# A change to a kernel

A Trainium2 kernel in Tile. Each change is traced through the code before it is run; then its result is given, and at the end why.

## The inputs

From the reference program:

~~~python
D_MODEL = 1024
BATCH = 1
SEQ = 1024
DEPTH = 2
N_MIXERS = 2
N_MLSTM_LAYERS = (DEPTH + N_MIXERS - 1) // N_MIXERS
N_ATTN_LAYERS = DEPTH // N_MIXERS
MLSTM_HEADS = 4
MLSTM_QK_DIM = D_MODEL // (2 * MLSTM_HEADS)
MLSTM_V_DIM = D_MODEL // MLSTM_HEADS
MLSTM_CHUNK = 128
MLSTM_N_GATES = 4 * MLSTM_HEADS
MLSTM_IN_WIDTH = 2 * MLSTM_HEADS * MLSTM_QK_DIM + 2 * D_MODEL + MLSTM_N_GATES
FGATE_BIAS_LO = 3.0
FGATE_BIAS_HI = 6.0
ATTN_HEAD_DIM = 64
ATTN_Q_HEADS = D_MODEL // ATTN_HEAD_DIM
ATTN_KV_HEADS = 4
ATTN_GROUP = ATTN_Q_HEADS // ATTN_KV_HEADS
WINDOW = 128
ATTN_BLOCK = 128
ATTN_IN_WIDTH = (ATTN_Q_HEADS + 2 * ATTN_KV_HEADS) * ATTN_HEAD_DIM
ROPE_THETA = 10000.0
D_FF = -(-(8 * D_MODEL) // (3 * 256)) * 256
EPS = 1e-6
kernel_name = "bidir_mlstm_swa_hybrid_trunk"
_drawn_inputs = setup_inputs
def setup_inputs(seed: int = 0) -> dict:
    key = jax.random.key(seed)
    ks = jax.random.split(key, 16)
    f32 = jnp.float32
    def w(k, shape, fan_in):
        return jax.random.normal(k, shape, f32) * (fan_in ** -0.5)
    x = jax.random.normal(ks[0], (BATCH, SEQ, D_MODEL), f32)
    positions = jnp.broadcast_to(jnp.arange(SEQ, dtype=jnp.int32), (BATCH, SEQ))
    norm_mix_w = 1.0 + 0.02 * jax.random.normal(ks[1], (DEPTH, D_MODEL), f32)
    norm_ffn_w = 1.0 + 0.02 * jax.random.normal(ks[2], (DEPTH, D_MODEL), f32)
    norm_final_w = 1.0 + 0.02 * jax.random.normal(ks[3], (D_MODEL,), f32)
    mlstm_w_in = w(ks[4], (N_MLSTM_LAYERS, D_MODEL, MLSTM_IN_WIDTH), D_MODEL)
    fbias = jnp.linspace(FGATE_BIAS_LO, FGATE_BIAS_HI, MLSTM_HEADS, dtype=f32)
    base = jnp.stack([jnp.zeros_like(fbias), fbias, jnp.zeros_like(fbias), fbias], axis=0)
    mlstm_b_gate = (base[None] + 0.1 * jax.random.normal(ks[5], (N_MLSTM_LAYERS, 4, MLSTM_HEADS), f32)
                    ).reshape(N_MLSTM_LAYERS, MLSTM_N_GATES)
    mlstm_norm_w = 1.0 + 0.02 * jax.random.normal(ks[6], (N_MLSTM_LAYERS, D_MODEL), f32)
    mlstm_w_out = w(ks[7], (N_MLSTM_LAYERS, D_MODEL, D_MODEL), D_MODEL)
    attn_w_in = w(ks[8], (N_ATTN_LAYERS, D_MODEL, ATTN_IN_WIDTH), D_MODEL)
    attn_sink = 0.5 * jax.random.normal(ks[9], (N_ATTN_LAYERS, ATTN_Q_HEADS), f32)
    attn_w_out = w(ks[10], (N_ATTN_LAYERS, ATTN_Q_HEADS * ATTN_HEAD_DIM, D_MODEL), ATTN_Q_HEADS * ATTN_HEAD_DIM)
    ffn_w_in = w(ks[11], (DEPTH, D_MODEL, 2 * D_FF), D_MODEL)
    ffn_w_out = w(ks[12], (DEPTH, D_FF, D_MODEL), D_FF)
    return {"x": x, "positions": positions, "norm_mix_w": norm_mix_w, "norm_ffn_w": norm_ffn_w,
            "norm_final_w": norm_final_w, "mlstm_w_in": mlstm_w_in, "mlstm_b_gate": mlstm_b_gate,
            "mlstm_norm_w": mlstm_norm_w, "mlstm_w_out": mlstm_w_out, "attn_w_in": attn_w_in,
            "attn_sink": attn_sink, "attn_w_out": attn_w_out, "ffn_w_in": ffn_w_in,
            "ffn_w_out": ffn_w_out}
def setup_inputs(seed=0):
    import zlib
    import numpy as np
    out = dict(_drawn_inputs(seed))
    spreads = {}
    factors = {'norm_ffn_w': 2.905,
     'norm_final_w': 8.987,
     'mlstm_norm_w': 4.691,
     'attn_sink': 64.0,
     'attn_w_in': 2.725,
     'attn_w_out': 2.731}
    for name, (base, spread) in spreads.items():
        noise = np.random.default_rng([zlib.crc32(name.encode()), seed]).standard_normal(out[name].shape)
        drawn = base * np.exp(spread * noise) if base else spread * noise
        out[name] = __import__('jax').numpy.asarray(drawn.astype(out[name].dtype))
    for name, factor in factors.items():
        out[name] = (out[name] * factor).astype(out[name].dtype)
    return out
~~~

## The kernel

This version passes the check below. Parts that the changes do not touch are left out, as marked.

~~~python
import math
from contextlib import ExitStack, contextmanager
from fractions import Fraction
import numpy as np
import concourse.bass as bass
import concourse.tile as tile
from concourse import mybir
from concourse._compat import with_exitstack
from concourse.masks import make_identity
F32 = mybir.dt.float32
F32R = mybir.dt.float32r
I32 = mybir.dt.int32
AF = mybir.ActivationFunctionType
ALU = mybir.AluOpType
PSUM = bass.MemoryType.PSUM
DRAM = bass.MemoryType.DRAM
P = 128
S = 1024
D = 1024
KT = D // P
HALF = 512
NH = 4
DV = 256
VX = DV + 2
NC = 8
DFF = 2816
NF = DFF // P
EPS = 1e-6
NEG = -3.0e38
SLAB = 2 * S
N_SLABS = 21
FF_CHUNKS = ((0, 5), (5, 10), (10, 16), (16, 22))
NQ = 20
MAGIC = 12582912.0
TWO_PI = 6.283185307179586
def _pieces(n, bits):
    rest = Fraction("6.28318530717958647692528676655900576839433879875021164194988918461563281257")
    out = []
    for _ in range(n):
        step = Fraction(2) ** (math.floor(math.log2(float(rest))) - bits + 1)
        q = (rest / step).__floor__() * step
        out.append(float(q))
        rest -= q
    return out
def weave(main, fill=()):
    n = 0
    for i, m in enumerate(main):
        m()
        while n < len(fill) * (i + 1) // len(main):
            fill[n]()
            n += 1
def three(pairs):
    return [(l[a], r[b]) for a, b in ((0, 0), (0, 1), (1, 0)) for l, r in pairs]
class Trunk:
    def __init__(self, ctx, tc, h):
        self.tc, self.nc, self.h = tc, tc.nc, h
        self.n = 0
        pool = lambda name, bufs: ctx.enter_context(tc.tile_pool(name=name, bufs=bufs))
        self.const = pool("const", 1)
        self.wp = pool("wp", 2)
        self.sl = pool("sl", N_SLABS)
        dram = ctx.enter_context(tc.tile_pool(name="keep", bufs=1, space=DRAM))
        self.ykeep = [dram.tile([P, SLAB], F32, name=f"ykeep{i}") for i in range(6)]
        self.gkeep = dram.tile([4, NH, S], F32, name="gkeep")
        self.xkeep = dram.tile([P, KT, S], F32, name="xkeep")
        self.rkeep = dram.tile([4, 64, P], F32, name="rkeep")
        self.bounce = [dram.tile([4, 4, 32, S], F32, name=f"bounce{i}") for i in range(5)]
        self.pending = None
        self.cut_tiles = []
        self.tiles = self.feed(self.sources())
    def nm(self, s):
        self.n += 1
        return f"{s}_{self.n}"
    @contextmanager
    def phase(self, name, n_t2, banks):
        tc = self.tc
        with tc.tile_pool(name=name, bufs=2) as tmp:
            with tc.tile_pool(name=name + "p", bufs=2, space=PSUM) as ps:
                self.tmp, self.n_t2, self.ps, self.banks = tmp, n_t2, ps, banks
                yield
    def slab(self, dtype=F32):
        return self.sl.tile([P, SLAB], dtype, name=self.nm("slab"), tag="slab")
    def t(self, shape, dtype, tag, bufs):
        return self.tmp.tile(shape, dtype, name=self.nm(tag), tag=tag, bufs=bufs)
    def t2(self, dtype=F32):
        return self.t([P, HALF], dtype, "t2", self.n_t2)
    def bank(self, tag):
        return self.ps.tile([P, HALF], F32, name=self.nm(tag), tag=tag, bufs=self.banks[tag])
    def setup(self):
        nc, c = self.nc, self.const
        self.nw = c.tile([P, 6, KT], F32, name="nw")
        nc.sync.dma_start(self.nw, self.h["norms"])
        next(self.tiles)
        self.ident = c.tile([P, P], F32, name="ident")
        make_identity(nc, self.ident)
        self.ones_r = c.tile([P, P], F32R, name="ones")
        self.ones = self.ones_r.bitcast(F32)
        nc.vector.memset(self.ones, 1.0)
        self.mhalf = c.tile([P, NC], F32, name="mhalf")
        nc.vector.memset(self.mhalf, -0.5)
    def sources(self):
        h = self.h
        out = [(h["m_gate"], P)]
        out += [(h["m_in"][u], D) for u in range(3 * NH)]
        out += [(h["m_out"][u], D) for u in range(4)]
        ffn = [[], []]
        for i in range(2):
            for f0, f1 in FF_CHUNKS:
                ffn[i] += [(h["ffn_in"][i, f], D) for f in range(f0, f1)]
                ffn[i] += [(h["ffn_out"][i, dp, :, 2 * f0 * P:2 * f1 * P], (f1 - f0) * P) for dp in range(KT // 2)]
        att = [(h["a_in"][u], D) for u in range(6)] + [(h["a_out"][u], D) for u in range(4)]
        return out + ffn[0] + att + ffn[1]
    def feed(self, srcs):
        def load(i):
            raw = self.slab()
            self.nc.sync.dma_start(raw[:, :srcs[i][0].shape[-1]], srcs[i][0])
            return raw
        nxt = load(0)
        yield
        for i, (src, cols) in enumerate(srcs):
            raw, n = nxt, src.shape[-1]
            for o in range(0, n, cols):
                if o + cols == n and i + 1 < len(srcs):
                    nxt = load(i + 1)
                yield raw[:, o:o + cols], cols
    def cut(self, dst=None, fast=False):
        nc = self.nc
        r, n = next(self.tiles)
        if dst is None:
            hi = self.wp.tile([P, D], F32R, name=self.nm("wh"), tag="wh", bufs=2)
            lo = self.wp.tile([P, D], F32R, name=self.nm("wl"), tag="wl", bufs=2)
        else:
            hi, lo = dst[:, :n], dst[:, n:2 * n]
        m = n // 2 if fast else n
        for o in range(0, n, m):
            c = slice(o, o + m)
            nc.scalar.activation(hi[:, c], r[:, c], AF.Copy)
            (nc.vector if fast else nc.gpsimd).tensor_tensor(lo[:, c], r[:, c], hi[:, c].bitcast(F32), op=ALU.subtract)
        return hi, lo
    def w(self, fast=False):
        return self.cut_tiles.pop() if self.cut_tiles else self.cut(fast=fast)
    def ahead(self):
        if not self.cut_tiles:
            self.cut_tiles.append(self.cut())
    def split(self, hi, lo, src, eng=None):
        self.nc.scalar.activation(hi, src, AF.Copy)
        (eng or self.nc.vector).tensor_tensor(lo, src, hi.bitcast(F32), op=ALU.subtract)
    def split_scaled(self, hi, lo, src, scale):
        self.nc.scalar.activation(hi, src, AF.Copy, scale=scale)
        self.nc.vector.scalar_tensor_tensor(
            lo, src, scale, hi.bitcast(F32), op0=ALU.mult, op1=ALU.subtract
        )
    def mm3(self, out, pairs, start=True, stop=True):
        jobs = three(pairs)
        for i, (l, r) in enumerate(jobs):
            self.nc.tensor.matmul(
                out, lhsT=l, rhs=r,
                start=start and i == 0, stop=stop and i == len(jobs) - 1,
            )
    def product(self, pairs, done, n, rows=P, cols=HALF, bank="mm"):
        st = {}
        def part(i):
            if i == 0:
                p = pairs()
                st["ps"] = self.bank(bank)[:rows, :cols]
                st["jobs"] = three(p[:-1]) + three(p[-1:])
            jobs = st["jobs"]
            for j in range(len(jobs) * i // n, len(jobs) * (i + 1) // n):
                l, r = jobs[j]
                self.nc.tensor.matmul(st["ps"], lhsT=l, rhs=r, start=j == 0, stop=j == len(jobs) - 1)
            if i == n - 1:
                done(st["ps"])
        return [lambda i=i: part(i) for i in range(n)]
    def load_x(self, src):
        self.x = [self.slab() for _ in range(4)]
        for half in range(2):
            o = slice(half * HALF, (half + 1) * HALF)
            for j in range(4):
                self.nc.sync.dma_start(
                    self.x[j].rearrange("p (k t) -> p k t", k=2)[:, :, o], src[:, 2 * j:2 * j + 2, o]
                )
    def xv(self, d, half):
        o = (d % 2) * S + half * HALF
        return self.x[d // 2][:, o:o + HALF]
    def xt(self, d, t, n):
        o = (d % 2) * S + t
        return self.x[d // 2][:, o:o + n]
    def norm_begin(self, which, final=False):
        self.which = which
        self.seen = [0, 0]
        self.final = final
        self.R = self.const.tile([P, S], F32, name=self.nm("R"), tag="R", bufs=1)
        self.rcol = self.const.tile([P, NC], F32, name=self.nm("rcol"), tag="rcol", bufs=1)
        if not final:
            self.hn = [[self.slab(F32R) for _ in range(4)] for _ in range(2)]
    def hnv(self, k, half):
        o = (k % 2) * S + half * HALF
        return self.hn[0][k // 2][:, o:o + HALF], self.hn[1][k // 2][:, o:o + HALF]
    def norm_split(self, d, half):
        self.split_scaled(*self.hnv(d, half), self.xv(d, half), self.nw[:, self.which, d:d + 1])
    def norm_square(self, d, half):
        nc = self.nc
        x, acc = self.xv(d, half), self.Rv(half)
        n = self.seen[half]
        self.seen[half] += 1
        if n == 0:
            nc.scalar.activation(acc, x, AF.Square)
            return
        sq = self.t2()
        nc.scalar.activation(sq, x, AF.Square)
        eng = nc.vector if n == KT - 1 else nc.gpsimd
        eng.tensor_tensor(acc, acc, sq, op=ALU.add)
    def norm_direct(self, half):
        nc = self.nc
        V, G = nc.vector, nc.gpsimd
        a, b = (self.slab() for _ in range(2))
        for d in range(KT):
            x = self.xv(d, half)
            sq = (b if d % 2 else a)[:, d // 2 * HALF:(d // 2 + 1) * HALF]
            if half and d < 6:
                nc.scalar.activation(sq, x, AF.Square)
            else:
                G.tensor_tensor(sq, x, x, op=ALU.mult)
        V.tensor_tensor(a[:, :S], a[:, :S], b[:, :S], op=ALU.add)
        G.tensor_tensor(a[:, S:], a[:, S:], b[:, S:], op=ALU.add)
        yield
        V.tensor_tensor(a[:, :S], a[:, :S], a[:, S:], op=ALU.add)
        V.tensor_tensor(self.Rv(half), a[:, :HALF], a[:, HALF:S], op=ALU.add)
        yield
    def norm_add(self, d, half):
        self.norm_split(d, half)
        self.norm_square(d, half)
    def rsqrt(self, out, ss, n, tag, w):
        nc = self.nc
        v = self.t([P, w], F32, tag + "v", 2)
        g = self.t([P, w], F32, tag + "g", 2)
        nc.vector.tensor_scalar(v, ss, 1.0 / n, EPS, op0=ALU.mult, op1=ALU.add)
        nc.gpsimd.tensor_tensor(out, v, self.mhalf[:, :w], op=ALU.pow)
        for _ in range(2):
            nc.vector.scalar_tensor_tensor(g, out, -0.5, out, op0=ALU.mult, op1=ALU.mult)
            nc.vector.tensor_tensor(g, g, v, op=ALU.mult)
            nc.vector.scalar_tensor_tensor(out, g, 1.5, out, op0=ALU.add, op1=ALU.mult)
    def norm_sums(self, half):
        nc = self.nc
        pss = self.bank("mx")
        acc = self.Rv(half)
        for j in range(4):
            nc.tensor.matmul(
                pss[:, j:j + 1], lhsT=acc[:, j * P:(j + 1) * P], rhs=self.ones[:, 0:1], start=True, stop=True
            )
        self.rsqrt(self.rcol[:, half * 4:half * 4 + 4], pss[:, 0:4], D, "n", 4)
# ... lines 252 to 266 left out
    def norm_rows(self, half):
        self.spread(half * HALF, HALF)
# ... lines 269 to 282 left out
    def last_sums(self, t, n):
        nc = self.nc
        pss = self.bank("mx")
        m, c = n // P, t // P
        for j in range(m):
            o = slice(t + j * P, t + (j + 1) * P)
            nc.tensor.matmul(pss[:, j:j + 1], lhsT=self.R[:, o], rhs=self.ones[:, 0:1], start=True, stop=False)
            nc.tensor.matmul(
                pss[:, j:j + 1], lhsT=self.sq[:, j * P:(j + 1) * P], rhs=self.ones[:, 0:1], start=False, stop=True
            )
        self.rsqrt(self.rcol[:, c:c + m], pss[:, :m], D, "n", m)
    def last_out(self, t, n):
# ... lines 295 to 305 left out
        R = self.R[:, t:t + n]
# ... lines 307 to 312 left out
    def norm_end(self):
        sums = lambda: [self.norm_sums(half) for half in range(2)]
        rows = lambda: [self.norm_rows(half) for half in range(2)]
        self.pending = [sums, rows]
    def settle(self):
        if self.pending:
            self.pending.pop(0)()
    def Rv(self, half):
        return self.R[:, half * HALF:(half + 1) * HALF]
    def dense_pairs(self, w, half, m=P):
        hi, lo = w
        return [((hi[:, k * m:(k + 1) * m], lo[:, k * m:(k + 1) * m]), self.hnv(k, half)) for k in range(KT)]
    def dense(self, w, half, m=P, bank="mm"):
        box = []
        for f in self.product(lambda: self.dense_pairs(w, half, m), box.append, 1, rows=m, bank=bank):
            f()
        return box[0]
    def v_parts(self, done):
        st = {}
        def part(c, j, n, i):
# ... lines 333 to 342 left out
            jobs = three(pairs)
            for a in range(len(jobs) * i // n, len(jobs) * (i + 1) // n):
                l, r = jobs[a]
                self.nc.tensor.matmul(
                    st[c], lhsT=l, rhs=r, start=j == 0 and a == 0, stop=j == 1 and a == len(jobs) - 1
                )
            if j == 1 and i == n - 1:
# ... lines 350 to 352 left out
    def ffn(self, i, which, final=False, between=None, spill=None):
        nc = self.nc
        def gate(f, half, pg, pu, ht):
            s = self.t2()
            nc.vector.tensor_tensor(s, pg, self.Rv(half), op=ALU.mult)
            nc.scalar.activation(s, s, AF.Silu)
            nc.gpsimd.tensor_tensor(s, s, self.Rv(half), op=ALU.mult)
            nc.vector.tensor_tensor(s, s, pu, op=ALU.mult)
            o = half * HALF
            self.split(ht[:, o:o + HALF], ht[:, S + o:S + o + HALF], s)
        for ci, (f0, f1) in enumerate(FF_CHUNKS):
            last = ci == len(FF_CHUNKS) - 1
            nk = f1 - f0
            hs = []
# ... lines 367 to 399 left out
                def tokens(d, t, n):
                    po = self.bank("mm")[:, :n]
                    w = ws[d]
                    self.mm3(po, [
                        (
                            (w[0][:, k * P:(k + 1) * P], w[1][:, k * P:(k + 1) * P]),
                            (hs[k][:, t:t + n], hs[k][:, S + t:S + t + n]),
                        )
                        for k in range(nk)
                    ])
                    self.last_add(d, t, n, po)
# ... lines 411 to 452 left out
            def done(po):
                x = self.xv(d, half)
                nc.vector.tensor_tensor(x, x, po, op=ALU.add)
                if last:
                    self.norm_add(d, half)
            return self.product(pairs, done, 6)
        return sum((piece(d, half) for d in range(KT) for half in range(2)), [])
    def take_back(self, kept, y):
        raw = self.slab()
        self.nc.sync.dma_start(raw, kept)
        def part(half, j):
            if j == 0:
                y.append(self.slab(F32R))
            t, o = y[half], j * HALF
            self.split(
                t[:, o:o + HALF], t[:, S + o:S + o + HALF],
                raw[:, j * S + half * HALF:j * S + (half + 1) * HALF], self.nc.vector if j else self.nc.gpsimd,
            )
        return [lambda half=half, j=j: part(half, j) for half in range(2) for j in range(2)]
    def gates(self):
        nc, h, c = self.nc, self.h, self.rows_pool
        V, A, T = nc.vector, nc.scalar, nc.tensor
        w = self.w()
        bg = c.tile([16, 1], F32, name="bg")
        A.dma_start(bg, h["bgate"])
        rows = self.rows_pool.tile([P, SLAB], F32R, name="rows")
        nc.gpsimd.memset(rows.bitcast(F32), 0.0)
        E = self.t2()[:, :P]
# ... lines 481 to 486 left out
        self.sel = c.tile([P, P], F32R, name="sel")
        V.tensor_copy(self.sel, E)
        gr = self.slab()
        Q = 64
# ... lines 491 to 506 left out
        yield
        V.scalar_tensor_tensor(a, F, -1.0, F, op0=ALU.mult, op1=ALU.max)
        A.activation(e, a, AF.Exp, scale=-1.0)
        V.tensor_scalar(a, e, 2.0, None, op0=ALU.add)
# ... lines 511 to 519 left out
        def scan(out, d0, d1, op0, op1):
            V.tensor_tensor_scan(out[0:32], d0[0:32], d1[0:32], NEG if op1 == ALU.max else 0.0, op0=op0, op1=op1)
            V.tensor_tensor_scan(
                out[32:Q][:, ::-1], d0[32:Q][:, ::-1], d1[32:Q][:, ::-1],
                NEG if op1 == ALU.max else 0.0, op0=op0, op1=op1,
            )
        scan(b, self.ones[:Q], F, ALU.mult, ALU.add)
        u = tl[:Q, 10 * P:13 * P].rearrange("p (j l) -> p j l", l=P)
        V.tensor_tensor(u[:, 0], I, b, op=ALU.subtract)
        cm = z
        scan(cm, self.ones[:Q], u[:, 0], ALU.mult, ALU.max)
        sm = c.tile([Q, 6], F32, name="msmall")
        bl, cl, am, mp, ml, nml = (sm[:, j:j + 1] for j in range(6))
# ... lines 533 to 543 left out
        for k in range(2 * NH):
            f = slice(k * NC, (k + 1) * NC)
            d0, d1, o = (row[:, j * Q:(j + 1) * Q][:, f] for j in range(3))
            if k >= NH:
                d0, d1, o = d0[:, ::-1], d1[:, ::-1], o[:, ::-1]
            V.tensor_tensor_scan(o, d0, d1, 0.0, op0=ALU.add, op1=ALU.max)
        r3 = lambda j: row[:, j * Q:(j + 1) * Q].rearrange("p (k c) -> p k c", c=NC)
        V.tensor_copy(r3(3)[:, :NH, 1:NC], r3(2)[:, :NH, 0:NC - 1])
# ... lines 552 to 555 left out
        V.tensor_copy(mp, pm[:Q, 0:1])
        V.tensor_tensor(ml, mp, cl, op=ALU.max)
        V.tensor_scalar(nml, ml, -1.0, None, op0=ALU.mult)
        V.tensor_scalar(M, cm, mp, None, op0=ALU.max)
        rw = self.slab(F32R)[:Q, :4 * P].rearrange("p (j l) -> p j l", l=P)
        A.activation(rw[:, 0], M, AF.Copy, scale=-1.0)
# ... lines 562 to 580 left out
        self.col = c.tile([P, 3, Q], F32, name="col")
# ... lines 582 to 587 left out
        self.sp = c.tile([P, Q], F32, name="sp")
        V.tensor_copy(self.sp, pd[:, :Q])
    def cidx(self, c, d, hh):
        return 32 * d + hh * NC + c
    def m_in(self, hh, t):
        nc, h = self.nc, self.h
        V, A = nc.vector, nc.scalar
# ... lines 595 to 597 left out
            def pairs():
                if w == 0 and half == 0:
                    t["qk" if unit == 0 else "so"] = self.slab()
                if half == 0:
                    st["w"] = self.w()
                else:
                    self.ahead()
                return self.dense_pairs(st["w"], half)
            def done(ps):
                if unit == 0 and w == 0:
                    V.scalar_tensor_tensor(
                        dst(), ps, 128.0 ** -0.5, self.Rv(half), op0=ALU.mult, op1=ALU.mult
                    )
                else:
                    V.tensor_tensor(dst(), ps, self.Rv(half), op=ALU.mult)
                if unit:
                    A.activation(dst(), dst(), AF.Sigmoid)
            return self.product(pairs, done, 8)
        def value(c, ps):
            if c == 0:
                vx = t["vx"] = [
                    self.sl.tile([P, NC, VX], F32R, name=self.nm("vx"), tag="slab") for _ in range(2)
                ]
                for i, val in ((0, 1.0), (1, 0.0)):
                    V.memset(vx[i][:, :, DV:DV + 1].bitcast(F32), val)
                    V.memset(vx[i][:, :, DV + 1:VX].bitcast(F32), 0.0)
            vx = t["vx"]
            self.split_scaled(vx[0][:, c, :DV], vx[1][:, c, :DV], ps, self.rcol[:, c:c + 1])
        fs = sum((feature(u, w, half) for u in range(2) for w in range(2) for half in range(2)), [])
        return fs, self.v_parts(value)
    def m_mix(self, hh, st, keep):
        nc = self.nc
        V, A, G, T = nc.vector, nc.scalar, nc.gpsimd, nc.tensor
# ... lines 631 to 695 left out
        def part(t, d, cc):
            o = d * HALF + cc * P
            return t[:, o:o + P], t[:, S + o:S + o + P]
# ... lines 699 to 717 left out
        def step(s, d):
# ... lines 719 to 729 left out
            V.scalar_tensor_tensor(
                dn, pn[:, DV:DV + 1], -1.0, self.col[:, 2, self.cidx(c, d, hh):self.cidx(c, d, hh) + 1], op0=ALU.mult, op1=ALU.max
            )
            V.tensor_tensor(dn, dn, pn[:, DV:DV + 1], op=ALU.max)
            V.reciprocal(dn, dn)
            if s < 4:
# ... lines 736 to 742 left out
        def scale():
            st["rs"] = self.t([P, NC], F32, "rs", 2)
            self.rsqrt(st["rs"], st["ss"], DV, "m", NC)
# ... lines 746 to 779 left out
    def mlstm(self):
        nc, h = self.nc, self.h
        with ExitStack() as es:
            self.rows_pool = es.enter_context(self.tc.tile_pool(name="rows", bufs=1))
# ... lines 784 to 829 left out
    def rope_tables(self):
        nc = self.nc
        V, A = nc.vector, nc.scalar
# ... lines 833 to 837 left out
        invf = self.const.tile([P, 1], F32, name="invf")
# ... lines 839 to 857 left out
        lim = 3.1415925
        V.tensor_scalar(kl, r, lim, -lim, op0=ALU.min, op1=ALU.max)
        A.activation(self.sin, kl, AF.Sin)
        V.tensor_scalar(r1, r, 1.5707963267948966, None, op0=ALU.add)
        V.tensor_scalar(kh, r1, 3.141592653589793, -TWO_PI, op0=ALU.is_gt, op1=ALU.mult)
        V.tensor_tensor(r1, r1, kh, op=ALU.add)
        V.tensor_scalar(r1, r1, lim, -lim, op0=ALU.min, op1=ALU.max)
        A.activation(self.cos, r1, AF.Sin)
    def rope_in(self, u, scale, pre=None):
        nc = self.nc
        V, G = nc.vector, nc.gpsimd
        st = {"late": []}
        def first(half, p1):
            t = st[half] = self.slab()
            a, b, c, d = (t[:, j * HALF:(j + 1) * HALF] for j in range(4))
            o = half * HALF
            V.tensor_tensor(a, p1, self.cos[:, o:o + HALF], op=ALU.mult)
            V.tensor_tensor(d, p1, self.sin[:, o:o + HALF], op=ALU.mult)
        def second(half, p2):
            t = st[half]
            a, b, c, d = (t[:, j * HALF:(j + 1) * HALF] for j in range(4))
            o = half * HALF
            V.tensor_tensor(b, p2, self.sin[:, o:o + HALF], op=ALU.mult)
            V.tensor_tensor(c, p2, self.cos[:, o:o + HALF], op=ALU.mult)
            G.tensor_tensor(a, a, b, op=ALU.subtract)
            G.tensor_tensor(c, c, d, op=ALU.add)
            sp = self.slab(F32R)
            for j, src in ((0, a), (1, c)):
                hi, lo = (sp[:, (j + i) * HALF:(j + i + 1) * HALF] for i in (0, 2))
                if scale is None:
                    self.split(hi, lo, src)
                else:
                    self.split_scaled(hi, lo, src, scale)
            for q in range(4):
                nc.sync.dma_start(
                    self.bounce[u][:, q, :, o:o + HALF],
                    sp[:, q * HALF:(q + 1) * HALF].bitcast(F32),
                )
        def dense(w, half):
            def pairs():
                if half == 0:
                    st["w"] = self.w()
                else:
                    self.ahead()
                if pre and w == 0 and half == 1:
                    self.settle()
                if pre and w == 1 and half == 0:
                    self.settle()
                    pre()
                    for i, p in enumerate(st["late"]):
                        first(i, p)
                return self.dense_pairs(st["w"], half)
            def done(ps):
                if w:
                    second(half, ps)
                elif pre:
                    st["late"].append(ps)
                else:
                    first(half, ps)
            return self.product(pairs, done, 12)
        return sum((dense(w, half) for w in range(2) for half in range(2)), [])
    def load_q(self, g):
        self.qst[g] = [self.slab(F32R) for _ in range(2)]
        for i, t in enumerate(self.qst[g]):
            self.nc.sync.dma_start(
                t.bitcast(F32).rearrange("p (h s) -> p h s", h=2),
                self.bounce[1 + g][2 * i:2 * i + 2].rearrange("h q r s -> (q r) h s"),
            )
    def load_k(self, g):
        t = self.ks[g] = self.slab(F32R)
        for i in range(2):
            self.nc.sync.dma_start(
                t[64 * i:64 * i + 64].bitcast(F32).rearrange("p (a s) -> p a s", a=2),
                self.bounce[0][g].rearrange("(a j) r s -> (j r) a s", a=2),
            )
    def attn_values(self):
        def value(c, ps):
            if c == 0:
                self.vt = [
                    self.slab(F32R).rearrange("p (c g a e) -> p c g a e", c=NC, g=2, a=2) for _ in range(2)
                ]
            for j in range(2):
                src = ps[:, j * P:(j + 1) * P].rearrange("p (g e) -> p g e", g=2)
                v = self.vt[j]
                self.split_scaled(v[:, c, :, 0], v[:, c, :, 1], src, self.rcol[:, c:c + 1])
        return self.v_parts(value)
    @staticmethod
    def band(b):
        k0, k1 = max(b - 1, 0), min(b + 2, NC)
        return k0, k1 - k0
    def attn_soft(self, g, b, st):
        nc = self.nc
        V, A, G, T = nc.vector, nc.scalar, nc.gpsimd, nc.tensor
        k0, nk = self.band(b)
        n = nk * P
        m0 = (k0 - (b - 1)) * P
        def head(hd):
            if hd == 0:
                st["e"] = self.t([P, 4, 3 * P], F32, "e", 3)
                st["m"] = [self.t([P, 4], F32, "sm" + x, 3) for x in "mde"]
            e, (mx, dn, ek) = st["e"], st["m"]
            qst, kk = self.qst[g], self.ks[g]
            ps = self.bank("sc")
            lq = qst[hd // 2][:, (hd % 2) * S + b * P:(hd % 2) * S + (b + 1) * P]
            for j in range(2):
                T.matmul(
                    ps[:, :n], lhsT=lq, rhs=kk[:, j * S + k0 * P:j * S + (k0 + nk) * P],
                    start=j == 0, stop=j == 1,
                )
            c, s = slice(hd, hd + 1), slice(4 * g + hd, 4 * g + hd + 1)
            V.tensor_tensor_reduce(
                out=e[:, hd, :n], in0=ps[:, :n], in1=self.mask[:, m0:m0 + n], scale=1.0, scalar=self.nsink[:, s],
                op0=ALU.add, op1=ALU.min, accum_out=mx[:, c],
            )
            A.activation(e[:, hd, :n], e[:, hd, :n], AF.Exp, bias=mx[:, c], scale=-1.0, accum_out=dn[:, c])
            A.activation(ek[:, c], mx[:, c], AF.Exp, bias=self.sink[:, s])
        def scale(j):
            e, (mx, dn, ek) = st["e"], st["m"]
            d = dn[:, j:j + 2]
            V.tensor_tensor(d, d, ek[:, j:j + 2], op=ALU.add)
            V.reciprocal(d, d)
            G.tensor_tensor(
                e[:, j:j + 2, :n], e[:, j:j + 2, :n], d.unsqueeze(2).broadcast_to([P, 2, n]), op=ALU.mult,
            )
        return [lambda hd=hd: head(hd) for hd in range(4)], [lambda j=j: scale(j) for j in (0, 2)]
    def attn_tr(self, g, b, st):
        k0, nk = self.band(b)
        def block(t):
            pt = self.bank("tp")
            for i, hd in enumerate((0, 2, 1, 3)):
                self.nc.tensor.transpose(pt[:, i * P:(i + 1) * P], st["e"][:, hd, t * P:(t + 1) * P], self.ident)
            hi, lo = self.t2(F32R), self.t2(F32R)
            self.split(hi, lo, pt)
            st.setdefault("p", []).append((hi, lo))
        return [lambda t=t: block(t) for t in range(nk)]
    def attn_pv(self, g, b, st):
        nc = self.nc
        V, A, G = nc.vector, nc.scalar, nc.gpsimd
        pts = st["p"]
        vt = self.vt[g // 2][:, :, g % 2].rearrange("p c a e -> p c (a e)")
        k0, nk = self.band(b)
        po = self.bank("mx")
        for i in range(2 * nk):
            nc.tensor.matmul(
                po, lhsT=vt[:, k0 + i % nk, :], rhs=pts[i % nk][i // nk], start=i == 0, stop=i == 2 * nk - 1
            )
        t = self.R[:64, :HALF]
        A.activation(t, po[64:128], AF.Copy)
        o = self.R[:, HALF + b % 2 * 256:HALF + b % 2 * 256 + 256]
        for par in range(2):
            V.tensor_tensor(
                o[par * 64:par * 64 + 64], po[0:64, par * 256:par * 256 + 256], t[:, par * 256:par * 256 + 256],
                op=ALU.add,
            )
        o2 = o.rearrange("p (j t) -> p j t", j=2)
        if g < 2:
            keep = self.ykeep[3 + g].rearrange("p (j t) -> p j t", j=2)
            nc.sync.dma_start(keep[:, :, b * P:(b + 1) * P], o2)
        else:
            c = (b % 4) * P
            if c == 0:
                self.y23[g - 2].append(self.slab(F32R))
            yy = self.y23[g - 2][b // 4].rearrange("p (a j t) -> p a j t", a=2, j=2)
            self.split(yy[:, 0, :, c:c + P], yy[:, 1, :, c:c + P], o2, G)
    def attn_setup(self):
        nc = self.nc
        V, G = nc.vector, nc.gpsimd
        mask = self.mask = self.const.tile([P, 3 * P], F32, name="mask")
        G.memset(mask, 0.0)
        G.affine_select(
            out=mask[:, 0:P], in_=mask[:, 0:P], pattern=[[1, P]], compare_op=ALU.is_ge,
            fill=-NEG, base=0, channel_multiplier=-1,
        )
        G.affine_select(
            out=mask[:, 2 * P:], in_=mask[:, 2 * P:], pattern=[[-1, P]], compare_op=ALU.is_ge,
            fill=-NEG, base=0, channel_multiplier=1,
        )
        self.sink = self.const.tile([P, 16], F32, name="sink")
        nc.sync.dma_start(self.sink, self.h["sink"])
        self.nsink = self.const.tile([P, 16], F32, name="nsink")
        V.tensor_scalar(self.nsink, self.sink, -1.0, None, op0=ALU.mult)
    def attn(self):
        nc = self.nc
        def tables():
            for half in range(2):
                for tab in (self.cos, self.sin):
                    tb = tab[:, half * HALF:(half + 1) * HALF]
                    (nc.gpsimd if half else nc.vector).tensor_tensor(tb, tb, self.Rv(half), op=ALU.mult)
        with self.phase("a", 6, dict(mm=3, sc=2, tp=2, mx=1)):
            self.qst, self.ks, self.y23 = {}, {}, [[], []]
            weave(self.rope_in(1, -0.125, tables))
            weave(self.rope_in(0, None))
            values = self.attn_values()
            values[4:4] = [lambda: self.load_q(0)]
            values[12:12] = [lambda: self.load_k(0)]
            weave(values)
            units = [(g, b) for g in range(4) for b in range(NC)]
            n = len(units)
            st = [{} for _ in units]
            qs = sum((self.rope_in(1 + g, -0.125) for g in range(1, 4)), [])
            y01 = [[], []]
            outs = self.out_pair(y01)
            nq = no = 0
            backs = [None, None]
            for i in range(n + 3):
                so, sc = self.attn_soft(*units[i], st[i]) if i < n else ([], [])
                tr = self.attn_tr(*units[i - 2], st[i - 2]) if 2 <= i <= n + 1 else []
                pv = [lambda: self.attn_pv(*units[i - 3], st[i - 3])] if i >= 3 else []
                main = [pv, tr[:1], so[:1], tr[1:2], so[1:2], tr[2:], so[2:3] + sc[:1], so[3:], sc[1:]]
                main = [m for m in main if m]
                if i % NC == 6 and i < n - NC:
                    g = i // NC + 1
                    main[-1] += [lambda: self.load_q(g), lambda: self.load_k(g)]
                for j in range(2):
                    if i == NQ + (-1, -1)[j]:
                        backs[j] = self.take_back(self.ykeep[3 + j], y01[j])
                    if i == NQ + (-1, -1)[j] + 1:
                        for k, f in enumerate(backs[j]):
                            main[2 * k + j].append(f)
                if i == NQ:
                    self.load_x(self.xkeep)
                if i < NQ + 0:
                    k = len(qs) * (i + 1) // (NQ + 0)
                    fill, nq = qs[nq:k], k
                else:
                    k = max(0, len(outs) * (i - NQ - 0) // (n + 2 - NQ - 0))
                    fill, no = outs[no:k], k
                weave([lambda m=m: [f() for f in m] for m in main], fill)
            self.norm_begin(3)
            weave(self.out_pair(self.y23, True))
            self.norm_end()
    def dump(self):
        for j in range(4):
            self.nc.sync.dma_start(
                self.h["out"][:, 2 * j:2 * j + 2, :], self.x[j].rearrange("p (k t) -> p k t", k=2)
            )
    def run(self, stop=None):
        self.setup()
        self.mlstm()
        if stop == 1:
            return self.dump()
        with self.phase("f0", 10, dict(mm=6, mx=2)):
            self.attn_setup()
            self.ffn(0, 2, between=self.rope_tables, spill=self.xkeep)
        if stop == 2:
            return self.dump()
        self.attn()
        if stop == 3:
            return self.dump()
        with self.phase("f1", 10, dict(mm=6, mx=2)):
            self.ffn(1, 4, final=True)
@with_exitstack
def trunk(ctx: ExitStack, tc: tile.TileContext, h, stop=None):
    Trunk(ctx, tc, h).run(stop)
def _pack(w):
    k, n = w.shape[0] // P, w.shape[1]
    return w.reshape(k, P, n).transpose(1, 0, 2).reshape(P, k * n)
def _two(a, b):
    return np.concatenate([_pack(a), _pack(b)], axis=1)
def _pack_out(wo):
    w = wo.reshape(2, 4, P, 2, 4, P).transpose(0, 3, 2, 4, 1, 5)
    return np.ascontiguousarray(w).reshape(4, P, 2 * D)
def arrange(inp):
    g = lambda n: np.asarray(inp[n])
    out = {}
    out["x"] = np.ascontiguousarray(g("x")[0].T.reshape(KT, P, S).transpose(1, 0, 2))
    out["pos"] = np.ascontiguousarray(g("positions").reshape(1, S))
    j = np.arange(P) % 32
    out["invf"] = (np.float64(10000.0) ** (-j / 32.0)).astype(np.float32).reshape(P, 1)
    col = lambda v: v.reshape(KT, P).T
    nm, nf = g("norm_mix_w"), g("norm_ffn_w")
    out["norms"] = np.ascontiguousarray(np.stack(
        [col(nm[0]), col(nf[0]), col(nm[1]), col(nf[1]), col(g("norm_final_w")), col(g("mlstm_norm_w")[0])],
        axis=1,
    ))
    w = g("mlstm_w_in")[0]
    gw = w[:, 3072:].reshape(D, 4, 4)
    bg = g("mlstm_b_gate")[0].reshape(4, 4)
    kinds = [0, 2, 1, 3]
    out["bgate"] = np.ascontiguousarray(bg[kinds].reshape(16, 1))
    out["m_gate"] = _pack(np.ascontiguousarray(gw[:, kinds].reshape(D, 16)))
    units = []
    for hh in range(NH):
        units.append(_two(w[:, hh * P:(hh + 1) * P], w[:, 512 + hh * P:512 + (hh + 1) * P]))
        o = 2048 + hh * DV
        units.append(_two(w[:, o:o + P], w[:, o + P:o + DV]))
        wv = w[:, 1024 + hh * DV:1024 + (hh + 1) * DV]
        units.append(_two(wv[:512], wv[512:]))
    out["m_in"] = np.stack(units)
    out["m_out"] = _pack_out(g("mlstm_w_out")[0])
    w = g("attn_w_in")[0]
    wq = w[:, :1024].reshape(D, 16, 2, 32)
    wk = w[:, 1024:1280].reshape(D, 4, 2, 32)
    wv = w[:, 1280:]
    ab = lambda t: _two(*(np.ascontiguousarray(t[:, :, i]).reshape(D, P) for i in range(2)))
    qs = [ab(wq[:, 4 * q:4 * q + 4]) for q in range(4)]
    units = [qs[0], ab(wk), _two(wv[:512], wv[512:])] + qs[1:]
    out["a_in"] = np.stack(units)
    out["a_out"] = _pack_out(g("attn_w_out")[0])
    out["sink"] = np.ascontiguousarray(np.broadcast_to(g("attn_sink"), (P, 16)))
    fi, fo = g("ffn_w_in"), g("ffn_w_out")
    out["ffn_in"] = np.ascontiguousarray(
        fi.reshape(2, KT, P, 2, NF, P).transpose(0, 4, 2, 3, 1, 5)
    ).reshape(2, NF, P, 2 * D)
    fo = fo.reshape(2, NF, P, KT // 2, 2, P).transpose(0, 3, 2, 4, 1, 5)
    out["ffn_out"] = np.ascontiguousarray(np.concatenate(
        [fo[:, :, :, :, a:b].reshape(2, KT // 2, P, 2 * (b - a) * P) for a, b in FF_CHUNKS], axis=-1
    ))
    return out
def kernel(**inputs):
    import concourse.bacc as bacc
    from concourse.bass_utils import run_bass_kernel_spmd
    nc = bacc.Bacc("TRN2", target_bir_lowering=False, num_devices=1, dynamic_dma_scratch_size=1024)
    arrays, h = {}, {}
    for name, a in arrange(inputs).items():
        arrays[f"in_{name}_dram"] = a
        h[name] = nc.dram_tensor(
            f"in_{name}_dram", a.shape, mybir.dt.from_np(a.dtype), kind="ExternalInput"
        ).ap()
    h["out"] = nc.dram_tensor("out_0_dram", (P, KT, S), F32, kind="ExternalOutput").ap()
    with tile.TileContext(nc) as tc:
        trunk(tc, h)
    r = run_bass_kernel_spmd(nc, [arrays], core_ids=[0])
    o = r.results[0]["out_0_dram"]
    return np.ascontiguousarray(o.transpose(1, 0, 2).reshape(D, S).T).reshape(1, S, D)
~~~

## The check

Each version is built for the chip and then run in the instruction-level simulator with its race detector on. The run must end, and the outputs must be finite and agree with the reference within bounds. A version can fail by a data race, a semaphore race, a deadlock, NaN or inf, wrong values, a read of memory that it has not written, or a refusal by the build. The simulator fills memory that was never written with NaN and refuses most reads of bytes that still belong to an earlier tile. Tile gives a tile its slot at its first write; tiles of one tag take their slots in the order in which the code first writes them, while other ready work may be reordered; a deadlock over slots is found when the kernel is built.

## Change 1, to the kernel above

~~~diff
--- before.py
+++ after.py
@@ -30,7 +30,7 @@
 SLAB = 2 * S
 N_SLABS = 21
 FF_CHUNKS = ((0, 5), (5, 10), (10, 16), (16, 22))
-NQ = 20
+NQ = 19
 MAGIC = 12582912.0
 TWO_PI = 6.283185307179586
 def _pieces(n, bits):
@@ -1069,18 +1069,18 @@
                     g = i // NC + 1
                     main[-1] += [lambda: self.load_q(g), lambda: self.load_k(g)]
                 for j in range(2):
-                    if i == NQ + (-1, -1)[j]:
+                    if i == NQ + (-1, 0)[j]:
                         backs[j] = self.take_back(self.ykeep[3 + j], y01[j])
-                    if i == NQ + (-1, -1)[j] + 1:
+                    if i == NQ + (-1, 0)[j] + 1:
                         for k, f in enumerate(backs[j]):
                             main[2 * k + j].append(f)
                 if i == NQ:
                     self.load_x(self.xkeep)
-                if i < NQ + 0:
-                    k = len(qs) * (i + 1) // (NQ + 0)
+                if i < NQ + 1:
+                    k = len(qs) * (i + 1) // (NQ + 1)
                     fill, nq = qs[nq:k], k
                 else:
-                    k = max(0, len(outs) * (i - NQ - 0) // (n + 2 - NQ - 0))
+                    k = max(0, len(outs) * (i - NQ - 1) // (n + 2 - NQ - 1))
                     fill, no = outs[no:k], k
                 weave([lambda m=m: [f() for f in m] for m in main], fill)
             self.norm_begin(3)
~~~

### Trace

1. Hunk 1: `NQ` goes from 20 to 19. In hunk 2, `(-1, -1)` becomes `(-1, 0)`, which moves `take_back`, its raw "slab" tile and its parts, and hence the positions in `main`. `load_x(self.xkeep)` is tied to `i == NQ`, so four "slab" tiles move. The `qs` and `outs` shares now use `NQ + 1`. No shape, PSUM tag or operand changes.

2. Pacing. `NQ + 1` is 20, the old `NQ + 0`. `qs` has 3 x 4 x 12 = 144 parts: at i=0, k=7; at i=18, 144*19//20 = 136; at i=19, 144. For `outs`, the numerator factor i-20 and divisor 34-20 = 14 are unchanged. At i=20 k is 0, and at i=33 it is 13/14 of the list, as before. The real moves are `load_x` from i=20 to 19, the j=0 load from 19 to 18, and the j=0 parts from 20 to 19. For j=1 the load stays at 19 and the parts at 20.

3. Are the kept y values complete when read? `pv` runs unit i-3. Group 0 (units 0 to 7) writes `ykeep[3]` at i=3..10, and its read is at 18. Group 1 (units 8 to 15) writes `ykeep[4]` at i=11..18. Its read is emitted at i=19, ahead of that trip's `weave` but after all of trip 18, whose unit 15 wrote the last columns. Both are tile accesses on which Tile places the waits.

4. Do the indices `main[2 * k + j]` exist? At i=19 `tr` is unit 17 (b=1, nk=3) and all nine lists are non-empty; k=0..3 uses 0, 2, 4, 6. At i=20 unit 18 (b=2) also gives nine lists, using 1, 3, 5, 7. Part order stays (half 0, j 0), (half 0, j 1), (half 1, j 0), (half 1, j 1), so each `y[half]` is appended before its use. The `j` variable at loop level is not captured late: `take_back` binds `half` and `j` as defaults.

5. Is `y01` filled before `outs`? Parts for both groups are done by the end of i=20; `outs` gets its first parts at i=21. `out_pair` is partly left out, but its calls start no earlier than before.

6. Does the earlier `load_x` disturb `self.x` or read `xkeep` early? The remaining `qs` parts (136 to 143) use `hnv`, weights, PSUM and rope tables, not `self.x`. `xkeep` belongs to the earlier ffn phase, through `spill=self.xkeep`; the writing lines are left out, but that phase is emitted wholly before `attn`.

7. Slots, 21 of tag "slab". Before x at i=19: `hn` 8, `vt` 2, `qst[2]`/`ks[2]` 3, the raw of `a_out[0]` 1, the rope tables 1, rope `t` for half 1 is 1, and two take_back raws, 18 in all. The half-0 `t` and `sp` may linger until the splits and bounce DMAs of part 131 end. Four x tiles would bring 22, one more than the 21 slots.

8. Can the queue behind x lock? Later first writes are in order: `y23[0][0]` (unit 16, c==0, in `pv`), `y01[0][0]`, `y01[0][1]`, then `sp` of half 1 at part 143. They wait for `hn`. Its last readers are the matmuls of parts 136 to 143. These need weights cut already for part 120, `hn`, and the "mm" bank taken at part 132, and no newer slab. Their result is consumed by `second`, but reading `hn` ends before that. So eight slots free whether or not x has fitted.

9. Could a stalled `pv` split hold those matmuls indirectly? The split reads R and writes `y23`; it holds no "mm" bank. The "mx" bank is released by the adds into `o`, ahead of the split. ScalarE splits of `pt` might sit behind it only in a fixed order; ready work is free to move past an instruction lacking a slot. The dependency graph has no edge from the split to parts 136..143, so no cycle arises.

10. After `hn` goes: `vt` 2, q/k 3, weight 1, rope tables 1, `t` 1, raws 2, x 4, `y23` 1, `y01` 2, `sp` 1 make at most 18. At i=20 two more `y01` tiles make 20 at most, while raws, `t` and `sp` drain. From i=21 the set of live tiles is what it was. At i=18, raw0 early: 8+2+3+1+2+1 = 17, the rope tables make 18, and `sp` of half 0 makes 19; this fits.

11. Weighing. Arithmetic and operands are unchanged, and each moved read follows its writers. The riskiest access is the x DMA into slabs while `hn` lives, closed by `st["jobs"]` of the last `product` needing no new slab. The forecast is a pass, with slot deadlock as the remaining risk.

Verdict before the run: it passes the check (chance of passing: 86 in 100).

### Result

The version passed the check.

## Why change 1 passed

A near version produced NaN or inf:

~~~text
NonfiniteError: ykeep4_70 has 32768 nan elements, 12.5%
~~~

From that version to this one:

~~~diff
--- before.py
+++ after.py
@@ -1070,7 +1070,7 @@
                     main[-1] += [lambda: self.load_q(g), lambda: self.load_k(g)]
                 for j in range(2):
-                    if i == NQ + (-1, -1)[j]:
+                    if i == NQ + (-1, 0)[j]:
                         backs[j] = self.take_back(self.ykeep[3 + j], y01[j])
-                    if i == NQ + (-1, -1)[j] + 1:
+                    if i == NQ + (-1, 0)[j] + 1:
                         for k, f in enumerate(backs[j]):
                             main[2 * k + j].append(f)
~~~

The place that could most easily break is the read of `self.ykeep[3 + j]` for j=1. `attn_pv` writes `ykeep[4]` for units 8 to 15, and `pv` runs unit `i - 3`, so the last of them, unit 15 (g=1, b=7), is traced inside trip 18. `take_back` issues its load in the loop body before that trip's `weave`. With `NQ = 19`, the line `if i == NQ + (-1, 0)[j]:` puts the j=1 load at trip 19, after unit 15's DMA has been traced, so the read becomes an ordinary dependency on it.

The near version kept `(-1, -1)`, which puts that load at trip 18, ahead of unit 15's write. The message fits exactly: block b=7 fills 2 x 128 = 256 of 2048 columns, or 128 x 256 = 32768 elements, 12.5%, the part of `ykeep4` still unwritten. The message names the tile; its count matches one block, and that the block is b=7 follows from the traced order.

The rule comes from the code and the description of Tile: dependencies follow traced order, so a read traced before its writer does not wait for it. Group 0's writes end at trip 10, so its load at 18 is safe. The j=1 parts run at trip 20, and `outs` starts at 21, after them. The tighter slot use at trip 19 also built, as the pass shows.

On a chip. No chip run of this version is shown, and a pass in the simulator leaves that open.

The trace in hindsight. The forecast was right. Step 3 decided it: it places group 1's writes at i=11..18 and its read at i=19, after all of trip 18. The near version's 32768 elements confirm that margin of one trip.

The final step, however, ranked the x DMA as the riskiest access, while the near run points to the `ykeep[4]` load, which step 3 had already closed.

Steps 8 and 9 rest partly on assumed scheduling freedom ("ready work is free to move past"), and steps 5 and 6 on left-out lines of `out_pair` and `ffn`. The result settles the doubt over slots for this build, but not the reason given for it.

To carry over. When a software-pipelined loop's start index moves, recompute for each read-back of a DRAM tile the trip that traces its last write, and check whether the load is traced before or after that trip's work.
